# A change to a kernel

A Trainium2 kernel in raw Bass. Each change is traced through the code before it is run; then its result is given, and at the end why.

## The inputs

From the reference program:

~~~python
D_MODEL = 1024
BATCH = 1
SEQ = 256
DEPTH = 1
GRID_W = 64
CTX_LEN = 256
NA_HEADS = 8
NA_HEAD_DIM = 64
NA_WIDTH = NA_HEADS * NA_HEAD_DIM
NA_KH = 8
NA_KW = 16
DN_HEADS = 8
DN_DK = 64
DN_DV = 64
DN_QK_W = DN_HEADS * DN_DK
DN_WIDTH = DN_HEADS * DN_DV
DN_CONV_W = 2 * DN_QK_W + DN_WIDTH
DN_CHUNK = 64
CONV_K = 3
ROPE_BASE = 10000.0
EPS = 1e-6
PROJ_WIDTH = 4 * NA_WIDTH + DN_CONV_W + DN_WIDTH + 4 * DN_HEADS + 2 * D_MODEL
DEPTH_2 = 2
CHUNK = 64
SGU_GROUPS = 4
SGU_GROUP_DIM = 64
SGU_WIDTH = SGU_GROUPS * SGU_GROUP_DIM
SGU_BLOCK = 128
RET_HEADS = 4
RET_KDIM = 64
RET_VDIM = 64
POOL_WINDOWS = (2, 4, 8, 16)
POOL_GROUP_DIM = 64
POOL_WIDTH = 4 * POOL_GROUP_DIM
MLA_HEADS = 4
MLA_Q_RANK = 256
MLA_KV_RANK = 128
MLA_NOPE_DIM = 64
MLA_ROPE_DIM = 32
MLA_V_DIM = 64
Q_BLOCK = 128
N_BRANCH = 4
BRANCH_WIDTH = 256
D_FF = 2816
PLE_DIM = 256
ALPHA = (2 * DEPTH_2) ** 0.25
BETA = (8 * DEPTH_2) ** -0.25
LN_EPS = 1e-5
RMS_EPS = 1e-6
GN_EPS = 1e-5
IN_COLS = sum(IN_SIZES)
def setup_inputs(seed=0):
    out = dict(first_inputs(seed))
    for name, value in second_inputs(seed + 1).items():
        if name != "x":
            out[name + "_2"] = value
    return out
def setup_inputs(seed=0):
    import zlib
    import numpy as np
    out = dict(_drawn_inputs(seed))
    spreads = {}
    factors = {'ctx': 4.095,
     'mod_b': 8.0,
     'norm_w': 8.0,
     'na_q_norm': 8.0,
     'na_k_norm': 8.0,
     'na_rpb': 8.0,
     'dn_A_log': 2.939,
     'dn_norm_w': 8.0,
     'sgu_ln_g_2': 8.0,
     'sgu_ln_b_2': 8.0,
     'sgu_b_2': 3.332,
     'pool_scale_2': 5.162,
     'mla_q_norm_2': 8.0,
     'mla_kv_norm_2': 8.0}
    for name, (base, spread) in spreads.items():
        noise = np.random.default_rng([zlib.crc32(name.encode()), seed]).standard_normal(out[name].shape)
        drawn = base * np.exp(spread * noise) if base else spread * noise
        out[name] = jnp.asarray(drawn.astype(out[name].dtype))
    for name, factor in factors.items():
        out[name] = (out[name] * factor).astype(out[name].dtype)
    return out
~~~

## The kernel

This version passes the check below. Parts that the changes do not touch are left out, as marked.

~~~python
import concourse.bass as bass
from concourse import mybir
from contextlib import ExitStack
import numpy as np
P = 128
T = 256
D = 1024
KD = D // P
LAYERS = 2
FF = 2816
FK = FF // P
FB = FF // 256
H1, HD = 8, 64
RING = 4
SLOT = 4 * 512
ALPHA = (2 * LAYERS) ** 0.25
NEG = -1e30
CONST = {}
_at = 0
for _name, _width in [("ident", P), ("ones", P), ("upper_incl", P), ("lower_incl", P), ("upper", P), ("lower", P),
                      ("inv_freq", 48)]:
    CONST[_name] = (_at, _width)
    _at += _width
CONST_COMMON = _at
# ... lines 25 to 27 left out
CONST_FIRST = _at
# ... lines 29 to 33 left out
CONST_COLS = _at
# ... lines 35 to 38 left out
    PAR1[_name] = (_at, _width)
    _at += _width
PAR1_COLS = _at
PAR2 = {}
_at = 0
for _name, _width in [("sgu_g", 256), ("sgu_b", 256), ("pool_scale", 256), ("q_norm", 256), ("kv_norm", 128),
                      ("sgu_bias", 4), ("pool_w", 256), ("sgu_w", 512), ("w_uq", 768), ("w_ukv", 512), ("pT", 512)]:
    PAR2[_name] = (_at, _width)
    _at += _width
PAR2_COLS = _at
SLOTS_1 = 12 + 24 + 1 + 2 + 2 + 4
SLOTS_L = 2 * FB + FB + 25 + 4 + 4 + 5 + 3 * FB
HALVES = 2
SPLIT_FFN = 3 * FB
SPLIT_SLOTS = []
for _layer in range(LAYERS):
    _at = SLOTS_1 + _layer * SLOTS_L
    for _first, _count in ((0, SPLIT_FFN), (SPLIT_FFN + 33, 4), (SPLIT_FFN + 38, SPLIT_FFN)):
        SPLIT_SLOTS += range(_at + _first, _at + _first + _count)
SPLIT_L = len(SPLIT_SLOTS) // LAYERS
def build(nc, stream, const, const_2, par1, par2, ln_params, rpb_bands, x_in, ctx_in, positions, out):
# ... lines 60 to 62 left out
    ALU = mybir.AluOpType
    ACT = mybir.ActivationFunctionType
    AX = mybir.AxisListType.X
    ctx = ExitStack()
    with ctx:
        def sb(name, cols, dt=f32):
            return ctx.enter_context(nc.sbuf_tensor(name, [P, cols], dt))
        sems = {}
        def S(name):
            if name not in sems:
                sems[name] = ctx.enter_context(nc.semaphore(name))
            return sems[name]
# ... lines 75 to 81 left out
        psum = ctx.enter_context(nc.psum_tensor("psum", [P, 8 * 512], f32))
        def carve(at, *dims):
            n = int(np.prod(dims))
            v = arena[:, at:at + n]
            if len(dims) == 1:
                return v
            if len(dims) == 2:
                return v.rearrange("p (a b) -> p a b", b=dims[1])
            return v.rearrange("p (a b c) -> p a b c", b=dims[1], c=dims[2])
        def rounded(name, at, *dims):
            n = int(np.prod(dims))
            v = nc.alloc_sbuf_tensor_at(name, [P, n], f32r, offset=arena_at + 4 * at, align_bytes=32)
            if len(dims) == 1:
                return v[:, :]
            return v[:, :].rearrange("p (a b) -> p a b", b=dims[1])
        small_at = [0]
        def tiny(*dims):
            n = int(np.prod(dims))
            v = small[:, small_at[0]:small_at[0] + n]
            small_at[0] += n
            assert small_at[0] <= 1360
            if len(dims) == 2:
                v = v.rearrange("p (a b) -> p a b", b=dims[1])
            if len(dims) == 3:
                v = v.rearrange("p (a b c) -> p a b c", b=dims[1], c=dims[2])
            return v
        def K(name, a=0, b=None):
            at, width = CONST[name] if name in CONST else CONST_2[name]
            return cst[:, at + a:at + (width if b is None else b)]
        def P1(name, a=0, b=None):
            at, width = PAR1[name]
            return pr1[:, at + a:at + (width if b is None else b)]
        ident = K("ident")
        xtok = carve(0, 2, D)
# ... lines 116 to 127 left out
        Z = 24576
# ... lines 129 to 134 left out
        U = [Z, Z + 8192]
# ... lines 136 to 147 left out
        bias = carve(Z, 2, 8, 256)
# ... lines 149 to 151 left out
        pT = carve(Z + 8192, 2, 512)
# ... lines 153 to 182 left out
        xT = carve(2048, KD, T)
        xT_hi = rounded("xT_hi", 2048, KD, T)
        xT_lo = rounded("xT_lo", 33024, KD, T)
# ... lines 186 to 191 left out
        lnp = carve(11776, 6, D)
        pr2 = carve(17920, PAR2_COLS)
# ... lines 194 to 197 left out
        V = 4096
# ... lines 199 to 201 left out
        RP = carve(V + 2048, 4, 384)
# ... lines 203 to 210 left out
        mpT = carve(V + 1024, 2, 384)
        merged = carve(38464, 2, D)
        ple = carve(21760, 2, D)
        ytmp = carve(21760 + 8192 - 0, 2, 512)
        rot = carve(V + 3584, 2, 512)
        half_out = carve(9728, 2, D)
        gtmp = carve(V + 4608, 256)
        dtmp = dntok[:, 2, 0:512]
        cs2 = tiny(2, 2, 48)
        posf = tiny(2)
        ang = tiny(2, 48)
        turns = tiny(2, 48)
        small_at[0] = 0
        css2 = tiny(2, 2)
        kpe = tiny(2, 32)
        rt4 = tiny(4, 64)
        cr = tiny(2, 2)
        st6 = tiny(2, 12)
        mv2 = tiny(2, 2)
        rst = tiny(2, 2)
# ... lines 231 to 235 left out
        def changing(x, d, lev):
            v = x.rearrange("p h (g x s) -> p h g x s", x=2, s=2 ** lev)
            return v[:, :, :, d, :]
# ... lines 239 to 242 left out
        def bank(b):
            return psum[:, b * 512:(b + 1) * 512]
        def take(eng, name):
            b, use = groups[name]
            eng.wait_ge(full[b], use + 1)
            return bank(b), empty[b]
        def moved(eng, name):
            b, use = groups[name]
            eng.wait_ge(empty[b], use + 1)
        def summed(eng, name):
            b, use = groups[name]
            eng.wait_ge(full[b], use + 1)
        block = ctx.enter_context(nc.Block())
        @block.tensor
        def _(pe):
            state = {"slot": 0, "owed": 0, "split": 0}
            def open_bank(name):
                n = len(groups)
                b, use = n % 8, n // 8
                groups[name] = (b, use)
                if use:
                    pe.wait_ge(empty[b], use)
                return bank(b), full[b]
            def owe(ins, sem=None):
                if sem is not None:
                    ins.then_inc(sem, 1)
                elif state["owed"]:
                    ins.then_inc(S("slots_used"), state["owed"])
                    state["owed"] = 0
            def mm(o, lhsT, rhs, first=True, last=True, sem=None):
                owe(nc.tensor.matmul(o, lhsT, rhs, start=first, stop=last), sem)
            def tr(o, i, sem=None):
                owe(nc.tensor.transpose(o, i, ident), sem)
            def weights():
                s = state["slot"]
                pe.wait_ge(S(f"slot{s % RING}_loaded"), 16 * (s // RING + 1))
                state["slot"] += 1
                return ring[:, (s % RING) * SLOT:(s % RING + 1) * SLOT]
            def chunks(n, width=512, keep=False):
                per = SLOT // width if width == 512 else n
                held = []
                def chunk(k):
                    while len(held) <= k // per:
                        if held and not keep:
                            state["owed"] += 1
                        held.append(weights())
                    return held[k // per][:, (k % per) * width:(k % per + 1) * width]
                def done():
                    state["owed"] += len(held) if keep else 1
                return chunk, done
            def gemm(name, lhs, tiles, nk, width=512, source=None):
                w, done = source or chunks(nk, width)
                outs = [open_bank((name, t)) for t in tiles]
                for k in range(nk):
                    for t, (o, sem) in zip(tiles, outs):
                        mm(o[:, 0:width], lhs[:, k, t * P:(t + 1) * P], w(k), k == 0, k == nk - 1,
                           sem if k == nk - 1 else None)
                if source is None:
                    done()
            def split_chunks():
                held = []
                def chunk(k):
                    if len(held) <= k // 4:
                        state["owed"] += bool(held)
                        held.append(state["split"])
                        assert SPLIT_SLOTS[state["split"]] == state["slot"]
                        state["slot"] += 1
                        state["split"] += 1
                        held_half[0] = 0
                    j = held[k // 4]
                    if held_half[0] <= k % 4 // 2:
                        held_half[0] = k % 4 // 2 + 1
                        pe.wait_ge(S("w_lo_done"), 2 * j + held_half[0])
                    at = slice(k % 4 * 512, (k % 4 + 1) * 512)
                    return w_hi[:, j % HALVES, at], w_lo[:, j % HALVES, at]
                held_half = [0]
                def done():
                    state["owed"] += 1
                return chunk, done
            def split_gemm(name, hi, lo, tiles, nk, source=None, base=0):
                w, done = source or split_chunks()
                outs = [open_bank((name, t)) for t in tiles]
                for k in range(nk):
                    for t, (o, sem) in zip(tiles, outs):
                        wh, wl = w(base + k)
                        at = slice(t * P, (t + 1) * P)
                        mm(o, hi[:, k, at], wh, k == 0, False)
                        mm(o, hi[:, k, at], wl, False, False)
                        mm(o, lo[:, k, at], wh, False, k == nk - 1, sem if k == nk - 1 else None)
                if source is None:
                    done()
# ... lines 334 to 349 left out
            def dn_transpose(c):
                pe.wait_ge(S("conv_act"), c + 1)
                o, sem = open_bank(("dnt", c))
                for t in range(4):
                    tr(o[:, t * P:(t + 1) * P], cact[:, c % 2, t * P:(t + 1) * P], sem if t == 3 else None)
# ... lines 355 to 398 left out
            def two(name, n, d, body, parity=False):
                for half in range(2):
                    o, sem = open_bank((name, n, d, half))
                    for i in range(4):
                        body(2 * i + half if parity else 4 * half + i, o[:, i * P:(i + 1) * P], sem if i == 3 else None)
# ... lines 404 to 418 left out
                    def kk(h, o, sem):
                        r = slice(64 * (h % 2), 64 * (h % 2) + 64)
                        mm(o, dkT[r, h // 2, t * P:(t + 1) * P], kbT[d][r, h // 2, :], sem=sem)
# ... lines 422 to 457 left out
                        def kq(h, o, sem):
                            r = slice(64 * (h % 2), 64 * (h % 2) + 64)
                            mm(o, dkT[r, h // 2, t * P:(t + 1) * P], dqT[r, h // 2, t * P:(t + 1) * P], sem=sem)
# ... lines 461 to 507 left out
            def na_scores(i):
                t, h = divmod(i, 8)
                r = slice(64 * (h % 2), 64 * (h % 2) + 64)
                o, sem = open_bank(("nas", i))
                mm(o, naqT[r, h // 2, t * P:(t + 1) * P], nakT[r, h // 2, :], sem=sem)
# ... lines 513 to 516 left out
            for i in range(18):
# ... lines 518 to 524 left out
                if i >= 2:
# ... lines 526 to 528 left out
                    for k in range(4):
                        mm(o[:, 0:64], pT[:, (i - 2) % 2, k * P:(k + 1) * P], nav[:, k, h * 64:(h + 1) * 64],
                           k == 0, k == 3, sem if k == 3 else None)
            def to_features(name, src, ready, count=2):
                pe.wait_ge(S(ready), count)
                for q in range(4):
                    o, sem = open_bank((name, q))
                    for j in range(2):
                        for t in range(2):
                            k = 2 * q + j
                            tr(o[:, (2 * j + t) * P:(2 * j + t + 1) * P], src(t, k), sem if j and t else None)
# ... lines 540 to 559 left out
            def ffn(L, f):
                def hidden(cb):
                    for t in range(2):
                        moved(pe, ((f"up{L}{f}", cb), t))
                    o, sem = open_bank((f"hT{L}{f}", cb))
                    for j in range(2):
                        for t in range(2):
                            tr(o[:, (2 * j + t) * P:(2 * j + t + 1) * P], hh[:, cb % 2, t, j * P:(j + 1) * P],
                               sem if j and t else None)
                for cb in range(FB):
                    split_gemm((f"up{L}{f}", cb), xT_hi, xT_lo, [0, 1], KD)
                    if cb:
                        hidden(cb - 1)
                hidden(FB - 1)
                for cb in range(FB):
                    moved(pe, (f"hT{L}{f}", cb))
                source = split_chunks()
                for cb in range(2):
                    split_gemm((f"down{L}{f}", cb), hfT_hi, hfT_lo, [0, 1], FK, source, cb * FK)
                source[1]()
            for L in range(LAYERS):
                def x_features(which):
                    to_features(f"xT{L}{which}", lambda t, k: xtok[:, t, k * P:(k + 1) * P], f"x{L}{which}")
                    for q in range(4):
                        moved(pe, (f"xT{L}{which}", q))
                x_features(0)
                ffn(L, 1)
                x_features(1)
                for b in range(4):
                    gemm((f"in{L}", b), xT, [0, 1], KD)
                gemm((f"in{L}", 4), xT, [0, 1], KD, 160)
                gemm((f"g{L}", 0), xT, [0, 1], KD)
                gemm((f"g{L}", 1), xT, [0, 1], KD)
                pe.wait_ge(S(f"sgu{L}"), 2)
                pe.wait_ge(S(f"par{L}_in"), 16)
                for t in range(2):
# ... lines 596 to 639 left out
                    mm(o, cT[:, 2, t * P:(t + 1) * P], par("w_ukv"), sem=sem)
# ... lines 641 to 646 left out
                           par("pool_w")[0:64, g * 64:(g + 1) * 64], sem=sem if g == 3 else None)
# ... lines 648 to 669 left out
                def mla_scores(h):
                    o, sem = open_bank((f"ms{L}", h))
                    mm(o[:, 0:P], mqT[0:96, h, 0:P], mkT[0:96, h, 0:P])
                    mm(o[:, P:384], mqT[0:96, h, P:T], mkT[0:96, h, :], sem=sem)
                def mla_probs(h):
                    pe.wait_ge(S(f"mP{L}"), h + 1)
                    o, sem = open_bank((f"mpT{L}", h))
                    for k in range(3):
                        tr(o[:, k * P:(k + 1) * P], msc[:, h % 2, k * P:(k + 1) * P], sem if k == 2 else None)
                def mla_out(h):
                    moved(pe, (f"mpT{L}", h))
                    o, sem = open_bank((f"mo{L}", h))
                    mm(o[:, 0:64], mpT[:, h % 2, 0:P], mv[:, 0, h * 64:(h + 1) * 64])
                    mm(o[:, 64:128], mpT[:, h % 2, P:T], mv[:, 0, h * 64:(h + 1) * 64], True, False)
                    mm(o[:, 64:128], mpT[:, h % 2, T:384], mv[:, 1, h * 64:(h + 1) * 64], False, True, sem)
# ... lines 685 to 710 left out
                for q in range(4):
                    moved(pe, (f"mgT{L}", q))
                for cb in range(2):
                    gemm((f"wo{L}", cb), yT, [0, 1], KD)
                x_features(2)
                for cb in range(2):
                    split_gemm((f"pg{L}", cb), xT_hi, xT_lo, [0, 1], KD)
                source = chunks(4)
                pTv = par("pT").rearrange("p (k t) -> p k t", t=T)
                for cb in range(2):
                    gemm((f"pp{L}", cb), pTv, [0, 1], 2, source=(lambda k, c=cb: source[0](2 * c + k), None))
                source[1]()
                ffn(L, 2)
            assert state["slot"] == SLOTS_1 + LAYERS * SLOTS_L, state
        @block.sync
        def _(sp):
            sp.dma_start(pr1[:, :], par1).then_inc(S("par_first_in"), 16)
            for s in range(SLOTS_1 + LAYERS * SLOTS_L):
                if s >= RING:
                    sp.wait_ge(S("slots_used"), s - RING + 1)
                sp.dma_start(ring[:, (s % RING) * SLOT:(s % RING + 1) * SLOT], stream[s, :, :])\
                  .then_inc(S(f"slot{s % RING}_loaded"), 16)
        @block.gpsimd
        def _(pool):
            pool.dma_start(xtok, x_in.rearrange("(t p) f -> p t f", p=P)).then_inc(S("x_in"), 16)
            pool.dma_start(ctxtok, ctx_in.rearrange("(t p) f -> p t f", p=P)).then_inc(S("ctx_in"), 16)
            pool.dma_start(cst[:, 0:CONST_FIRST], const).then_inc(S("const_in"), 16)
            pool.dma_start(pos_i[:, :], positions).then_inc(S("pos_in"), 16)
            pool.wait_ge(S("const_in"), 16)
            mul = lambda o, a, b: nc.gpsimd.tensor_tensor(o, a, b, ALU.mult)
            pool.wait_ge(S("g_ready"), 1)
            pool.wait_ge(S("qk_ready"), 1)
            pool.wait_ge(S("beta"), 1)
            summed(pool, ("g1_3", 1))
            for n in range(4):
                for d in range(2):
                    t = ORDER[d][n]
                    if n:
                        summed(pool, ("Y6", n - 1, d))
                        summed(pool, ("VN", n - 1, d))
                        summed(pool, ("SU", n - 1, d))
                    mask = K("lower") if d == 0 else K("upper")
                    mul(gm[d][:, :, :], lg[:, t, d * 8:d * 8 + 8].unsqueeze(2).to_broadcast([P, 8, P]),
                        mask.unsqueeze(1).to_broadcast([P, 8, P])).then_inc(S("gm"), 1)
                    kv = dntok[:, t, 512:1024].rearrange("p (h e) -> p h e", e=64)
                    mul(Rr[d].rearrange("p (h e) -> p h e", e=64), kv,
                        beta[:, t, d * 8:d * 8 + 8].unsqueeze(2).to_broadcast([P, 8, 64])).then_inc(S("kb"), 1)
                    if n < 3:
                        if n == 0 and d == 0:
                            moved(pool, "gc")
                        mul(kdec[d].rearrange("p (h e) -> p h e", e=64), kv,
                            egc[:, t, 16 + d * 8:24 + d * 8].unsqueeze(2).to_broadcast([P, 8, 64]))\
                            .then_inc(S("kdec"), 1)
            pool.wait_ge(S("odn"), 4)
            for t in range(2):
                for r in range(2):
                    row = 2 * t + r
                    pool.dma_start(bias[64 * r:64 * r + 64, t, :, :], rpb_bands[:, :, (3 - row) * 64:(7 - row) * 64])\
                        .then_inc(S("bias_in"), 16)
            parted = [0]
            def part(upto):
                while parted[0] < upto:
                    j = parted[0]
                    s = SPLIT_SLOTS[j] % RING
                    for i in range(2):
                        pool.wait_ge(S("w_hi_done"), 2 * j + i + 1)
                        at = i * SLOT // 2, (i + 1) * SLOT // 2
                        nc.gpsimd.tensor_tensor(w_lo[:, j % HALVES, at[0]:at[1]],
                                                ring[:, s * SLOT + at[0]:s * SLOT + at[1]],
                                                w_hi[:, j % HALVES, at[0]:at[1]].bitcast(f32), ALU.subtract)\
                            .then_inc(S("w_lo_done"), 1)
                    parted[0] += 1
            for L in range(LAYERS):
                if L:
                    part(L * SPLIT_L + 1)
                    pool.wait_ge(S(f"x{L}0"), 2)
                else:
                    pool.wait_ge(S("x00"), 2)
                    pool.dma_start(cst[:, CONST_COMMON:CONST_COLS], const_2).then_inc(S("const2_in"), 16)
                pool.dma_start(lnp, ln_params[L, :].rearrange("(a b) -> a b", b=D).partition_broadcast(P))\
                    .then_inc(S(f"ln{L}_in"), 16)
                pool.dma_start(pr2, par2[L, :, :]).then_inc(S(f"par{L}_in"), 16)
                part((L + 1) * SPLIT_L)
        @block.scalar
        def _(act):
            chain = [0]
            def note(ins):
                chain[0] += 1
                ins.then_inc(S("act_chain"), 1)
            def link(ins):
                note(ins)
                act.wait_ge(S("act_chain"), chain[0])
            A = nc.scalar.activation
            def copy(o, i):
                return A(o, i, ACT.Copy)
            def by128(ps):
                return ps.rearrange("p (a b) -> p a b", b=P)
            def evacuate(name, o, view=None):
                ps, free = take(act, name)
                copy(o, ps if view is None else view(ps)).then_inc(free, 1)
            act.wait_ge(S("par_first_in"), 16)
            A(silu_c[:, :, :], P1("c").rearrange("p (k c) -> p k c", c=2), ACT.Silu).then_inc(S("silu_c"), 1)
# ... lines 813 to 817 left out
            act.wait_ge(S("eps"), 3)
            A(rs1[:, 0:4], ss1[:, 0:4], ACT.Sqrt, bias=eps6, scale=1.0 / D).then_inc(S("rs1"), 1)
            act.wait_ge(S("modv"), 1)
            for k in range(KD):
# ... lines 822 to 828 left out
            def to_tokens(c):
                evacuate(("dnt", c), dntok[:, :, c * P:(c + 1) * P], by128)
# ... lines 831 to 906 left out
            act.wait_ge(S("on"), 1)
            A(on, hn[:, 0:2, 0:8], ACT.Sqrt, bias=eps6, scale=1.0 / 64).then_inc(S("on2"), 1)
            for q in range(4):
                evacuate(("o1T", q), oT[:, 2 * q:2 * q + 2, :], lambda ps: ps.rearrange("p (a b) -> p a b", b=T))
# ... lines 911 to 916 left out
            A(cs2[:, :, 1, :], ang, ACT.Sin).then_inc(S("sincos"), 1)
            A(cs2[:, :, 0, :], turns, ACT.Sin, bias=half_pi, scale=-1.0).then_inc(S("sincos"), 1)
            def root(name, count, o, i, eps, scale=1.0):
                act.wait_ge(S(name), count)
                A(o, i, ACT.Sqrt, bias=eps, scale=scale).then_inc(S(name + "_root"), 1)
            def ffn(L, f):
                for cb in range(FB + 1):
                    if cb < FB:
                        for t in range(2):
                            if cb >= 2:
                                moved(act, ((f"up{L}{f}", cb - 2), t))
                            ps, _ = take(act, ((f"up{L}{f}", cb), t))
                            A(hs[:, cb % 2, t, :], ps[:, 0:256], ACT.Silu).then_inc(S(f"silu{L}{f}"), 1)
                    if cb:
                        ps, _ = take(act, (f"hT{L}{f}", cb - 1))
                        copy(hfT_hi[:, 2 * cb - 2:2 * cb, :], by256(ps)).then_inc(S(f"hT_hi{L}{f}"), 1)
                for cb in range(2):
                    for t in range(2):
                        ps, free = take(act, ((f"down{L}{f}", cb), t))
                        A(half_out[:, t, cb * 512:(cb + 1) * 512], ps, ACT.Copy, scale=0.5).then_inc(free, 1)
            def norm_root(L, which):
                for t in range(2):
                    root(f"var{L}{which}", t + 1, rst[:, t, 0:1], mv2[:, t, 1:2], eps5)
            for L in range(LAYERS):
                def x_features(which):
                    for q in range(4):
                        if which == 1:
                            evacuate((f"xT{L}{which}", q), xT[:, 2 * q:2 * q + 2, :], by256)
                        else:
                            ps, _ = take(act, (f"xT{L}{which}", q))
                            copy(xT_hi[:, 2 * q:2 * q + 2, :], by256(ps)).then_inc(S(f"xT_hi{L}{which}"), 1)
                x_features(0)
                ffn(L, 1)
                norm_root(L, 1)
                x_features(1)
                for t in range(2):
                    ps, free = take(act, ((f"in{L}", 0), t))
# ... lines 954 to 974 left out
                def gate(b):
                    for t in range(2):
                        ps, free = take(act, ((f"g{L}", b), t))
                        A(gates[:, t, b * 512:(b + 1) * 512], ps, ACT.Sigmoid).then_inc(free, 1)
# ... lines 979 to 982 left out
                for q in range(2):
                    ps, free = take(act, (f"pl{L}", q))
                    copy(plT[0:64, 2 * q:2 * q + 2, :], by256(ps)[0:64]).then_inc(free, 1)
                gate(2)
                for t in range(2):
# ... lines 988 to 1005 left out
                def exps(h):
                    act.wait_ge(S(f"mmx{L}"), h + 1)
                    for t, (a, b) in enumerate(((0, P), (P, 384))):
                        ins = A(msc[:, h % 2, a:b], msc[:, h % 2, a:b], ACT.Exp, bias=mmx[:, h % 2, t:t + 1],
                                accum_out=msum[:, h, t:t + 1])
                    ins.then_inc(S(f"mP{L}"), 1)
                def probs(h):
                    if h >= 2:
                        summed(act, (f"mo{L}", h - 2))
                    evacuate((f"mpT{L}", h), mpT[:, h % 2, :], lambda ps: ps[:, 0:384])
# ... lines 1016 to 1037 left out
        def _(dve):
            chain = [0]
            def note(ins):
                chain[0] += 1
                ins.then_inc(S("dve_chain"), 1)
            def link(ins):
                note(ins)
                dve.wait_ge(S("dve_chain"), chain[0])
            V_ = nc.vector
            def mul(o, a, b):
                return V_.tensor_tensor(o, a, b, ALU.mult)
            def add(o, a, b):
                return V_.tensor_tensor(o, a, b, ALU.add)
            def sub(o, a, b):
                return V_.tensor_tensor(o, a, b, ALU.subtract)
            def heads(v, e=64):
                return v.rearrange("p (h e) -> p h e", e=e)
            def wide(v, e):
                return v.unsqueeze(2).to_broadcast([v.shape[0], v.shape[1], e])
            def over(v, n):
                return v.unsqueeze(1).to_broadcast([v.shape[0], n, v.shape[1]])
# ... lines 1059 to 1159 left out
            def halves(name, n, d, body, parity=False):
                for half in range(2):
                    ps, free = take(dve, (name, n, d, half))
                    body(slice(half, 8, 2) if parity else slice(4 * half, 4 * half + 4), ps.rearrange("p (a b) -> p a b", b=P)).then_inc(free, 1)
            for n in range(4):
# ... lines 1165 to 1174 left out
                def coupling(lev, d):
                    lm = "level_f" if d == 0 else "level_b"
                    if lev > 1:
                        summed(dve, (f"Y{lev - 1}", n, d))
                    else:
                        dve.wait_ge(S("Xt0"), 2 * n + d + 1)
                    mul(gm[d], Lt[d], over(K(lm, lev * P, (lev + 1) * P), 8)).then_inc(S("Bt"), 1)
# ... lines 1182 to 1191 left out
                for d in range(2):
# ... lines 1193 to 1195 left out
                    R = heads(Rr[d])
# ... lines 1197 to 1286 left out
            for br in range(2):
                for cb in range(2):
                    for t in range(2):
# ... lines 1290 to 1294 left out
                        else:
# ... lines 1296 to 1299 left out
                            note(ins)
                            dve.wait_ge(S("dve_chain"), chain[0])
            V_.tensor_scalar(nmx, rs1[:, 0:2], 0.0, None, ALU.mult).then_inc(S("m1"), 2)
            moved(dve, ("gbc", 1))
            for cb in range(2):
# ... lines 1305 to 1317 left out
            def head(upto):
                while headed[0] < upto:
                    j = headed[0]
                    slot = SPLIT_SLOTS[j]
                    dve.wait_ge(S(f"slot{slot % RING}_loaded"), 16 * (slot // RING + 1))
                    if j >= HALVES:
                        dve.wait_ge(S("slots_used"), SPLIT_SLOTS[j - HALVES] + 1)
                    for i in range(2):
                        at = (slot % RING) * SLOT + i * SLOT // 2
                        V_.tensor_copy(w_hi[:, j % HALVES, i * SLOT // 2:(i + 1) * SLOT // 2],
                                       ring[:, at:at + SLOT // 2]).then_inc(S("w_hi_done"), 1)
                    headed[0] += 1
            def x_features(L, which):
                for q in range(4):
                    ps, free = take(dve, (f"xT{L}{which}", q))
                    dve.wait_ge(S(f"xT_hi{L}{which}"), q + 1)
                    hi = xT_hi[:, 2 * q:2 * q + 2, :]
                    sub(xT_lo[:, 2 * q:2 * q + 2, :], by256(ps), hi.bitcast(f32)).then_inc(free, 1)
            def layer_norm(L, which, nxt, ahead=0):
                g, b = lnp[:, 2 * which - 2, :], lnp[:, 2 * which - 1, :]
                for t in range(2):
                    for half in range(2):
                        link(V_.bn_stats(st6[:, t, 6 * half:6 * half + 6], xtok[:, t, half * 512:(half + 1) * 512]))
                    V_.bn_aggr(mv2[:, t, :], st6[:, t, :]).then_inc(S(f"var{L}{which}"), 1)
                head(ahead)
                for t in range(2):
                    dve.wait_ge(S(f"var{L}{which}_root"), t + 1)
                    link(V_.reciprocal(rst[:, t, 0:1], rst[:, t, 0:1]))
                    xs = xtok[:, t, :]
                    link(V_.tensor_scalar(xs, xs, mv2[:, t, 0:1], rst[:, t, 0:1], ALU.subtract, ALU.mult))
                    link(mul(xs, xs, g))
                    add(xs, xs, b).then_inc(S(nxt), 1)
                dve.wait_ge(S(nxt), 2)
            def ffn(L, f, j):
                def hidden_lo(cb):
                    ps, free = take(dve, (f"hT{L}{f}", cb))
                    dve.wait_ge(S(f"hT_hi{L}{f}"), cb + 1)
                    hi = hfT_hi[:, 2 * cb:2 * cb + 2, :]
                    sub(hfT_lo[:, 2 * cb:2 * cb + 2, :], by256(ps), hi.bitcast(f32)).then_inc(free, 1)
                for cb in range(FB):
                    head(j + 2 * cb + 4)
                    for t in range(2):
                        if cb >= 2:
                            summed(dve, (f"hT{L}{f}", cb - 2))
                        dve.wait_ge(S(f"silu{L}{f}"), 2 * cb + t + 1)
                        ps, free = take(dve, ((f"up{L}{f}", cb), t))
                        mul(hh[:, cb % 2, t, :], ps[:, 256:512], hs[:, cb % 2, t, :]).then_inc(free, 1)
                    if cb:
                        hidden_lo(cb - 1)
                hidden_lo(FB - 1)
                head(j + SPLIT_FFN)
                for cb in range(2):
                    for t in range(2):
                        moved(dve, ((f"down{L}{f}", cb), t))
                        xs = xtok[:, t, cb * 512:(cb + 1) * 512]
                        link(V_.scalar_tensor_tensor(xs, xs, ALPHA, half_out[:, t, cb * 512:(cb + 1) * 512],
                                                     ALU.mult, ALU.add))
                        if f == 2:
                            link(add(xs, xs, ple[:, t, cb * 512:(cb + 1) * 512]))
            for L in range(LAYERS):
                par = lambda name: pr2[:, PAR2[name][0]:PAR2[name][0] + PAR2[name][1]]
                head(L * SPLIT_L + 1)
                x_features(L, 0)
                head(L * SPLIT_L + 2)
                ffn(L, 1, L * SPLIT_L)
                dve.wait_ge(S(f"ln{L}_in"), 16)
                dve.wait_ge(S(f"par{L}_in"), 16)
                layer_norm(L, 1, f"x{L}1")
                note(mul(wsgu, par("sgu_w").rearrange("p (g t) -> p g t", t=P), over(K("upper_incl"), 4)))
                for t in range(2):
                    moved(dve, ((f"in{L}", 0), t))
                    link(V_.bn_stats(st6[:, t, 0:6], prj[:, t, 256:512]))
                    V_.bn_aggr(mv2[:, t, :], st6[:, t, 0:6]).then_inc(S(f"sgv{L}"), 1)
                dve.wait_ge(S("sincos"), 2)
                for t in range(2):
# ... lines 1393 to 1412 left out
                for t in range(2):
# ... lines 1414 to 1417 left out
                    V_.scalar_tensor_tensor(prj[:, t, 2048:2176], prj[:, t, 2048:2176], css2[:, t, 1:2],
                                            par("kv_norm"), ALU.mult, ALU.mult).then_inc(S(f"cn{L}"), 1)
                for t in range(2):
                    kr = prj[:, t, 2176:2208]
# ... lines 1422 to 1484 left out
                for h in range(4):
# ... lines 1486 to 1491 left out
                    ins.then_inc(free, 1)
                V_.tensor_scalar(g4, g4, 0.0, None, ALU.mult).then_inc(S(f"y{L}"), 2)
                for n in range(4):
                    for cb in range(2):
# ... lines 1496 to 1509 left out
                for cb in range(2):
                    for t in range(2):
                        ps, free = take(dve, ((f"wo{L}", cb), t))
                        xs = xtok[:, t, cb * 512:(cb + 1) * 512]
                        V_.scalar_tensor_tensor(xs, xs, ALPHA, ps, ALU.mult, ALU.add).then_inc(free, 1)
                        moved(dve, ((f"wo{L}", cb), t))
                j = L * SPLIT_L + SPLIT_FFN
                layer_norm(L, 2, f"x{L}2", j + 2)
                x_features(L, 2)
                head(j + 4 + 2)
                for cb in range(2):
                    for t in range(2):
                        moved(dve, ((f"pg{L}", cb), t))
                        ps, free = take(dve, ((f"pp{L}", cb), t))
                        s = ple[:, t, cb * 512:(cb + 1) * 512]
                        mul(s, s, ps).then_inc(free, 1)
                ffn(L, 2, j + 4)
                layer_norm(L, 3, f"x{L + 1}0", (L + 1) * SPLIT_L + 1 if L + 1 < LAYERS else 0)
        @block.sync
        def _(sp):
            sp.wait_ge(S(f"x{LAYERS}0"), 2)
            sp.dma_start(out.rearrange("(t p) f -> p t f", p=P), xtok).then_inc(S("out_done"), 16)
            sp.wait_ge(S("out_done"), 16)
ORDER = [[2, 3, 0, 1], [3, 2, 1, 0]]
DN_SCALE = 64 ** -0.5
TWO_PI = [6.28125, 0.0019350051879882812, 3.019916050561733e-07]
def stream_of(pieces):
# ... lines 1537 to 1547 left out
    return slots
def column_blocks(w, width=512):
    return [w[k:k + P, c:c + width] for c in range(0, w.shape[1], width) for k in range(0, w.shape[0], P)]
def up_blocks(w):
    return [np.concatenate([w[k:k + P, c:c + 256], w[k:k + P, FF + c:FF + c + 256]], axis=1)
            for c in range(0, FF, 256) for k in range(0, D, P)]
# ... lines 1554 to 1590 left out
    for name, (at, width) in CONST.items():
        blob[:, at:at + width] = c[name]
    blob_2 = np.zeros((P, CONST_COLS - CONST_COMMON), f)
    for name, (at, width) in CONST_2.items():
        blob_2[:, at - CONST_COMMON:at - CONST_COMMON + width] = c[name]
    return blob, blob_2
def blob_of(layout, cols, parts):
    blob = np.zeros((P, cols), np.float32)
    for name, (at, width) in layout.items():
        blob[:parts[name].shape[0], at:at + width] = parts[name]
    return blob
def chunk_rows(w):
    return w.reshape(-1, P, w.shape[1]).transpose(1, 0, 2).reshape(P, -1)
def layout(x):
# ... lines 1605 to 1612 left out
    for L in range(LAYERS):
# ... lines 1614 to 1620 left out
    col = lambda v: v.reshape(-1, P).T
# ... lines 1622 to 1626 left out
    par2 = np.stack([blob_of(PAR2, PAR2_COLS, {
        "sgu_g": rows(x["sgu_ln_g_2"][L]), "sgu_b": rows(x["sgu_ln_b_2"][L]), "pool_scale": rows(x["pool_scale_2"][L]),
        "q_norm": rows(x["mla_q_norm_2"][L]), "kv_norm": rows(x["mla_kv_norm_2"][L]), "sgu_bias": x["sgu_b_2"][L].T,
        "pool_w": x["pool_w_2"][L].transpose(1, 0, 2).reshape(64, 256),
        "sgu_w": x["sgu_w_2"][L].transpose(2, 0, 1).reshape(P, 512),
        "w_uq": chunk_rows(x["mla_w_uq_2"][L]), "w_ukv": x["mla_w_ukv_2"][L],
        "pT": chunk_rows(np.ascontiguousarray(x["p_2"][L, 0].T))}) for L in range(LAYERS)])
    ln = np.stack([np.concatenate([x[n][L] for n in ("ln1_g_2", "ln1_b_2", "ln2_g_2", "ln2_b_2", "ln3_g_2", "ln3_b_2")])
                   for L in range(LAYERS)])
    rpb = np.zeros((8, 7, 127), np.float32)
    rpb[:, :, 48:79] = x["na_rpb"][0][:, 4:11]
    bands = np.stack([rpb[:, :, 63 - cq:127 - cq].reshape(8, 7 * 64) for cq in range(64)])
    const, const_2 = constants()
    return {
# ... lines 1641 to 1644 left out
def kernel(**inputs):
    import concourse.bacc as bacc
    from concourse.bass_utils import run_bass_kernel_spmd
    arrays = {n: np.ascontiguousarray(a) for n, a in layout({k: np.asarray(v) for k, v in inputs.items()}).items()}
    nc = bacc.Bacc("TRN2", target_bir_lowering=False, num_devices=1, dynamic_dma_scratch_size=4096)
    args = {n: nc.dram_tensor(n, a.shape, mybir.dt.from_np(a.dtype), kind="ExternalInput").ap()
            for n, a in arrays.items()}
    out = nc.dram_tensor("out", (T, D), mybir.dt.float32, kind="ExternalOutput").ap()
    build(nc, out=out, **args)
    r = run_bass_kernel_spmd(nc, [arrays], core_ids=[0])
    return r.results[0]["out"].reshape(1, T, D)
~~~

## The check

Each version is built for the chip and then run in the instruction-level simulator with its race detector on. The run must end, and the outputs must be finite and agree with the reference within bounds. A version can fail by a data race, a semaphore race, a deadlock, NaN or inf, wrong values, a read of memory that it has not written, or a refusal by the build. The simulator fills memory that was never written with NaN and refuses most reads of bytes that still belong to an earlier tile.

## Change 1, to the kernel above

~~~diff
--- before.py
+++ after.py
@@ -42,10 +42,11 @@
 PAR2 = {}
 _at = 0
 for _name, _width in [("sgu_g", 256), ("sgu_b", 256), ("pool_scale", 256), ("q_norm", 256), ("kv_norm", 128),
-                      ("sgu_bias", 4), ("pool_w", 256), ("sgu_w", 512), ("w_uq", 768), ("w_ukv", 512), ("pT", 512)]:
+                      ("sgu_bias", 4), ("pool_w", 256), ("sgu_w", 512), ("w_uq", 768), ("w_ukv", 512), ("pT", 512), ("ln_T", 48)]:
     PAR2[_name] = (_at, _width)
     _at += _width
 PAR2_COLS = _at
+LN_NAMES = ("ln1_g_2", "ln1_b_2", "ln2_g_2", "ln2_b_2", "ln3_g_2", "ln3_b_2")
 SLOTS_1 = 12 + 24 + 1 + 2 + 2 + 4
 SLOTS_L = 2 * FB + FB + 25 + 4 + 4 + 5 + 3 * FB
 HALVES = 2
@@ -214,8 +215,13 @@
         ytmp = carve(21760 + 8192 - 0, 2, 512)
         rot = carve(V + 3584, 2, 512)
         half_out = carve(9728, 2, D)
+        norm_out = half_out
+        xT_sum = carve(33024, KD, T)
         gtmp = carve(V + 4608, 256)
         dtmp = dntok[:, 2, 0:512]
+        def ln_column(L, which, k):
+            at = PAR2["ln_T"][0] + 16 * ((which - 1) % 3) + k
+            return pr2[:, at:at + 1], pr2[:, at + 8:at + 9]
         cs2 = tiny(2, 2, 48)
         posf = tiny(2)
         ang = tiny(2, 48)
@@ -290,10 +296,12 @@
                 def done():
                     state["owed"] += len(held) if keep else 1
                 return chunk, done
-            def gemm(name, lhs, tiles, nk, width=512, source=None):
+            def gemm(name, lhs, tiles, nk, width=512, source=None, pairs=None):
                 w, done = source or chunks(nk, width)
                 outs = [open_bank((name, t)) for t in tiles]
                 for k in range(nk):
+                    if pairs and k % 2 == 0:
+                        moved(pe, (pairs, k // 2))
                     for t, (o, sem) in zip(tiles, outs):
                         mm(o[:, 0:width], lhs[:, k, t * P:(t + 1) * P], w(k), k == 0, k == nk - 1,
                            sem if k == nk - 1 else None)
@@ -319,10 +327,12 @@
                 def done():
                     state["owed"] += 1
                 return chunk, done
-            def split_gemm(name, hi, lo, tiles, nk, source=None, base=0):
+            def split_gemm(name, hi, lo, tiles, nk, source=None, base=0, pairs=None):
                 w, done = source or split_chunks()
                 outs = [open_bank((name, t)) for t in tiles]
                 for k in range(nk):
+                    if pairs and k % 2 == 0:
+                        moved(pe, (pairs, k // 2))
                     for t, (o, sem) in zip(tiles, outs):
                         wh, wl = w(base + k)
                         at = slice(t * P, (t + 1) * P)
@@ -567,7 +577,8 @@
                             tr(o[:, (2 * j + t) * P:(2 * j + t + 1) * P], hh[:, cb % 2, t, j * P:(j + 1) * P],
                                sem if j and t else None)
                 for cb in range(FB):
-                    split_gemm((f"up{L}{f}", cb), xT_hi, xT_lo, [0, 1], KD)
+                    split_gemm((f"up{L}{f}", cb), xT_hi, xT_lo, [0, 1], KD,
+                               pairs=f"xT{L}0" if f == 1 and cb == 0 else None)
                     if cb:
                         hidden(cb - 1)
                 hidden(FB - 1)
@@ -579,14 +590,13 @@
                 source[1]()
             for L in range(LAYERS):
                 def x_features(which):
-                    to_features(f"xT{L}{which}", lambda t, k: xtok[:, t, k * P:(k + 1) * P], f"x{L}{which}")
-                    for q in range(4):
-                        moved(pe, (f"xT{L}{which}", q))
+                    source = xtok if L == 0 and which == 0 else norm_out
+                    to_features(f"xT{L}{which}", lambda t, k: source[:, t, k * P:(k + 1) * P], f"x{L}{which}")
                 x_features(0)
                 ffn(L, 1)
                 x_features(1)
                 for b in range(4):
-                    gemm((f"in{L}", b), xT, [0, 1], KD)
+                    gemm((f"in{L}", b), xT, [0, 1], KD, pairs=None if b else f"xT{L}1")
                 gemm((f"in{L}", 4), xT, [0, 1], KD, 160)
                 gemm((f"g{L}", 0), xT, [0, 1], KD)
                 gemm((f"g{L}", 1), xT, [0, 1], KD)
@@ -714,7 +724,7 @@
                     gemm((f"wo{L}", cb), yT, [0, 1], KD)
                 x_features(2)
                 for cb in range(2):
-                    split_gemm((f"pg{L}", cb), xT_hi, xT_lo, [0, 1], KD)
+                    split_gemm((f"pg{L}", cb), xT_hi, xT_lo, [0, 1], KD, pairs=None if cb else f"xT{L}2")
                 source = chunks(4)
                 pTv = par("pT").rearrange("p (k t) -> p k t", t=T)
                 for cb in range(2):
@@ -782,8 +792,8 @@
                     parted[0] += 1
             for L in range(LAYERS):
                 if L:
-                    part(L * SPLIT_L + 1)
-                    pool.wait_ge(S(f"x{L}0"), 2)
+                    part(L * SPLIT_L + 2)
+                    pool.wait_ge(S(f"x{L}0_tok"), 2)
                 else:
                     pool.wait_ge(S("x00"), 2)
                     pool.dma_start(cst[:, CONST_COMMON:CONST_COLS], const_2).then_inc(S("const2_in"), 16)
@@ -920,6 +930,8 @@
                 act.wait_ge(S(name), count)
                 A(o, i, ACT.Sqrt, bias=eps, scale=scale).then_inc(S(name + "_root"), 1)
             def ffn(L, f):
+                if L or f == 2:
+                    act.wait_ge(S(f"x{L}{2 * f - 2}_tok"), 2)
                 for cb in range(FB + 1):
                     if cb < FB:
                         for t in range(2):
@@ -940,11 +952,16 @@
             for L in range(LAYERS):
                 def x_features(which):
                     for q in range(4):
-                        if which == 1:
-                            evacuate((f"xT{L}{which}", q), xT[:, 2 * q:2 * q + 2, :], by256)
+                        ps, free = take(act, (f"xT{L}{which}", q))
+                        dst, done = (xT, free) if which == 1 else (xT_hi, S(f"xT_hi{L}{which}"))
+                        if L == 0 and which == 0:
+                            copy(dst[:, 2 * q:2 * q + 2, :], by256(ps)).then_inc(done, 1)
                         else:
-                            ps, _ = take(act, (f"xT{L}{which}", q))
-                            copy(xT_hi[:, 2 * q:2 * q + 2, :], by256(ps)).then_inc(S(f"xT_hi{L}{which}"), 1)
+                            for i in range(2):
+                                gain, shift = ln_column(L, which, 2 * q + i)
+                                ins = A(dst[:, 2 * q + i, :], ps[:, i * T:(i + 1) * T], ACT.Identity,
+                                        bias=shift, scale=gain)
+                            ins.then_inc(done, 1)
                 x_features(0)
                 ffn(L, 1)
                 norm_root(L, 1)
@@ -1330,24 +1347,35 @@
             def x_features(L, which):
                 for q in range(4):
                     ps, free = take(dve, (f"xT{L}{which}", q))
+                    value = by256(ps)
+                    if L or which:
+                        value = xT_sum[:, 2 * q:2 * q + 2, :]
+                        for i in range(2):
+                            gain, shift = ln_column(L, which, 2 * q + i)
+                            note(V_.tensor_scalar(value[:, i, :], ps[:, i * T:(i + 1) * T], gain, shift,
+                                                  ALU.mult, ALU.add))
+                        dve.wait_ge(S("dve_chain"), chain[0])
                     dve.wait_ge(S(f"xT_hi{L}{which}"), q + 1)
                     hi = xT_hi[:, 2 * q:2 * q + 2, :]
-                    sub(xT_lo[:, 2 * q:2 * q + 2, :], by256(ps), hi.bitcast(f32)).then_inc(free, 1)
+                    sub(xT_lo[:, 2 * q:2 * q + 2, :], value, hi.bitcast(f32)).then_inc(free, 1)
+            def stats(L, which, t, half):
+                link(V_.bn_stats(st6[:, t, 6 * half:6 * half + 6], xtok[:, t, half * 512:(half + 1) * 512]))
+                if half:
+                    V_.bn_aggr(mv2[:, t, :], st6[:, t, :]).then_inc(S(f"var{L}{which}"), 1)
             def layer_norm(L, which, nxt, ahead=0):
-                g, b = lnp[:, 2 * which - 2, :], lnp[:, 2 * which - 1, :]
-                for t in range(2):
-                    for half in range(2):
-                        link(V_.bn_stats(st6[:, t, 6 * half:6 * half + 6], xtok[:, t, half * 512:(half + 1) * 512]))
-                    V_.bn_aggr(mv2[:, t, :], st6[:, t, :]).then_inc(S(f"var{L}{which}"), 1)
                 head(ahead)
                 for t in range(2):
                     dve.wait_ge(S(f"var{L}{which}_root"), t + 1)
                     link(V_.reciprocal(rst[:, t, 0:1], rst[:, t, 0:1]))
+                    V_.tensor_scalar(norm_out[:, t, :], xtok[:, t, :], mv2[:, t, 0:1], rst[:, t, 0:1],
+                                     ALU.subtract, ALU.mult).then_inc(S(nxt), 1)
+                dve.wait_ge(S(nxt), 2)
+            def tokens(which, nxt):
+                for t in range(2):
                     xs = xtok[:, t, :]
-                    link(V_.tensor_scalar(xs, xs, mv2[:, t, 0:1], rst[:, t, 0:1], ALU.subtract, ALU.mult))
-                    link(mul(xs, xs, g))
-                    add(xs, xs, b).then_inc(S(nxt), 1)
-                dve.wait_ge(S(nxt), 2)
+                    link(mul(xs, norm_out[:, t, :], lnp[:, 2 * which - 2, :]))
+                    add(xs, xs, lnp[:, 2 * which - 1, :]).then_inc(S(nxt + "_tok"), 1)
+                dve.wait_ge(S(nxt + "_tok"), 2)
             def ffn(L, f, j):
                 def hidden_lo(cb):
                     ps, free = take(dve, (f"hT{L}{f}", cb))
@@ -1374,15 +1402,19 @@
                                                      ALU.mult, ALU.add))
                         if f == 2:
                             link(add(xs, xs, ple[:, t, cb * 512:(cb + 1) * 512]))
+                        stats(L, 2 * f - 1, t, cb)
             for L in range(LAYERS):
                 par = lambda name: pr2[:, PAR2[name][0]:PAR2[name][0] + PAR2[name][1]]
                 head(L * SPLIT_L + 1)
                 x_features(L, 0)
                 head(L * SPLIT_L + 2)
+                if L:
+                    tokens(3, f"x{L}0")
                 ffn(L, 1, L * SPLIT_L)
                 dve.wait_ge(S(f"ln{L}_in"), 16)
                 dve.wait_ge(S(f"par{L}_in"), 16)
                 layer_norm(L, 1, f"x{L}1")
+                tokens(1, f"x{L}1")
                 note(mul(wsgu, par("sgu_w").rearrange("p (g t) -> p g t", t=P), over(K("upper_incl"), 4)))
                 for t in range(2):
                     moved(dve, ((f"in{L}", 0), t))
@@ -1513,9 +1545,11 @@
                         xs = xtok[:, t, cb * 512:(cb + 1) * 512]
                         V_.scalar_tensor_tensor(xs, xs, ALPHA, ps, ALU.mult, ALU.add).then_inc(free, 1)
                         moved(dve, ((f"wo{L}", cb), t))
+                        stats(L, 2, t, cb)
                 j = L * SPLIT_L + SPLIT_FFN
                 layer_norm(L, 2, f"x{L}2", j + 2)
                 x_features(L, 2)
+                tokens(2, f"x{L}2")
                 head(j + 4 + 2)
                 for cb in range(2):
                     for t in range(2):
@@ -1525,9 +1559,10 @@
                         mul(s, s, ps).then_inc(free, 1)
                 ffn(L, 2, j + 4)
                 layer_norm(L, 3, f"x{L + 1}0", (L + 1) * SPLIT_L + 1 if L + 1 < LAYERS else 0)
+            tokens(3, f"x{LAYERS}0")
         @block.sync
         def _(sp):
-            sp.wait_ge(S(f"x{LAYERS}0"), 2)
+            sp.wait_ge(S(f"x{LAYERS}0_tok"), 2)
             sp.dma_start(out.rearrange("(t p) f -> p t f", p=P), xtok).then_inc(S("out_done"), 16)
             sp.wait_ge(S("out_done"), 16)
 ORDER = [[2, 3, 0, 1], [3, 2, 1, 0]]
@@ -1630,8 +1665,9 @@
         "pool_w": x["pool_w_2"][L].transpose(1, 0, 2).reshape(64, 256),
         "sgu_w": x["sgu_w_2"][L].transpose(2, 0, 1).reshape(P, 512),
         "w_uq": chunk_rows(x["mla_w_uq_2"][L]), "w_ukv": x["mla_w_ukv_2"][L],
-        "pT": chunk_rows(np.ascontiguousarray(x["p_2"][L, 0].T))}) for L in range(LAYERS)])
-    ln = np.stack([np.concatenate([x[n][L] for n in ("ln1_g_2", "ln1_b_2", "ln2_g_2", "ln2_b_2", "ln3_g_2", "ln3_b_2")])
+        "pT": chunk_rows(np.ascontiguousarray(x["p_2"][L, 0].T)),
+        "ln_T": np.concatenate([col(x[n][L]) for n in LN_NAMES], axis=1)}) for L in range(LAYERS)])
+    ln = np.stack([np.concatenate([x[n][L] for n in LN_NAMES])
                    for L in range(LAYERS)])
     rpb = np.zeros((8, 7, 127), np.float32)
     rpb[:, :, 48:79] = x["na_rpb"][0][:, 4:11]
~~~

### Trace

1. The hunks, in order.
- `PAR2` gains `("ln_T", 48)`; `LN_NAMES` is named.
- `norm_out = half_out` (columns 9728 to 11776). `xT_sum = carve(33024, KD, T)` lies on `xT_lo`. `ln_column` yields two [128,1] views of `pr2`.
- `gemm` and `split_gemm` gain `pairs`, a wait on one transposed bank per two k; the first up, in and pg gemms use it, and PE's `x_features` drops its four `moved` waits and reads `norm_out`, except at L=0, which=0.
- Pool parts one more slot, then waits on `x{L}0_tok`.
- ACT's `ffn` waits on a `_tok` semaphore. ACT's `x_features` applies gain and shift by Identity.
- DVE's `x_features` recomputes the affine from PSUM into `xT_sum`. `stats` moves into the residual loops. `layer_norm` writes `norm_out`; `tokens` writes `xtok`.
- The output DMA waits on `x20_tok`; the host packs `ln_T`.

2. Does the wider `pr2` run into its neighbour? The widths are 256·4+128 = 1152, then 4, 256, 512, 768, 512, 512, giving 3716, plus 48 = 3764. From 17920 that ends at 21684, below `ple = carve(21760, ...)`. The left-out carves are not settled by this, but the printed neighbour is clear.

3. Is `ln_T` indexed correctly? `col(v)` is `v.reshape(-1, P).T`, [128, 8] per vector. Six make 48 columns in the order g1, b1, g2, b2, g3, b3. `16 * ((which - 1) % 3) + k` gives 0, 16, and for which=0 32, which is ln3; `at + 8` is the matching shift. Column k, partition p is feature 128k+p, as in the transposed bank. The indices agree.

4. Which layer's `pr2` does x10 see? It needs layer 0's ln3. Pool overwrites `pr2` only after `pool.wait_ge(S(f"x{L}0_tok"), 2)`. DVE runs `x_features(1, 0)`, waiting on `xT_hi10` up to 4 and thus on ACT's reads, and then `tokens(3, "x10")`. Both engines' reads precede the DMA. For which=1, DVE waits `par{L}_in` before `layer_norm`, PE waits `x{L}1`, and ACT takes PE's banks, so ACT's read is ordered transitively.

5. Can Pool's longer `part(L * SPLIT_L + 2)` deadlock? It needs `w_hi_done` for j = SPLIT_L+1, issued by DVE's `head(L * SPLIT_L + 2)` before `tokens`. That head needs `slots_used` for the last split slot of layer 0. `source[1]()` leaves it owed and the first sem-less transpose of xT10 increments it. Those transposes need only `x10` and banks. DVE's tokens need nothing from Pool. No cycle appears.

6. Do the PE waits still cover `xT`? At k=0, 2, 4, 6, `moved(pe, (pairs, k // 2))` waits for bank q=0..3, which holds features 2q and 2q+1. `free` rises with DVE's last `sub` for which 0 and 2, after ACT's hi copy, and with ACT's second Identity for which 1. The output banks are the two after the four transposed ones, so they differ from them. Every later gemm follows the first in order on PE.

7. Is `norm_out` overwritten too early? ACT writes `half_out` in the down part of `ffn`, behind `x{L}{2f-2}_tok` at 2, so DVE's `tokens` has read it; PE's transposes precede the up banks ACT took. L=0, f=1 has no `norm_out` content. DVE overwrites `half_out` only after its linked residual reads. Whether `prj` or other left-out carves share 9728 to 11776 during `tokens(1, ...)` is not printed.

8. Are the moved statistics sound? Trips are (cb,t) = (0,0), (0,1), (1,0), (1,1). Each residual half is linked, or waited by `moved` for wo, before `bn_stats`. Each bn_stats is linked, and bn_aggr runs at cb=1 when both halves exist. `var` reaches 1 and then 2, matching `t + 1` in `norm_root`. The `norm_out` reads of `mv2` and `rst` finish at `dve.wait_ge(S(nxt), 2)`.

9. Are the operands legal? ACT Identity takes [128,1] bias and scale pointers, as the ScalarE page allows. DVE's `tensor_scalar` has one PSUM input and two f32 pointer scalars. `sub` then reads `xT_sum` and `hi` from SBUF and writes the same bytes as `xT_lo`, element on element, after the wait on the chain. These pass.

10. What orders the new DVE read of the transposed bank against ACT's read? Before the change DVE ran `take`, then `dve.wait_ge(S(f"xT_hi{L}{which}"), q + 1)`, and only then `sub(..., by256(ps), ...)`. ACT had finished with the bank by then. Now, with which=2 or L=1, the order is `take`, then `V_.tensor_scalar(value[:, i, :], ps[:, i * T:(i + 1) * T], ...)` for i=0 and 1, then the chain wait, and only after that the wait on `xT_hi`.

ACT runs `take(act, ...)` on the same `full[b]` count and issues two Identity reads of that `ps`. Nothing lies between the two engines: both are released by the fourth transpose of bank q.

11. First trip by hand, L=0, which=2, q=0. The fourth transpose raises `full[b]`. DVE has left `layer_norm` through the wait on `x02` = 2, which PE also needs before transposing, so DVE is normally already at `take`. ACT has done its second root before that, and its printed next use is this bank. ACT reads columns 0 to 256 of bank b while DVE reads the same 0 to 256, on all four quadrants. For q=1 to 3, DVE's sub for q-1 follows `xT_hi` at q, which orders nothing against ACT's reads of bank q.

Both accesses are reads, so does it matter? The Trainium skill's PSUM page says that ScalarE and VectorE reading one bank and quadrant together collide, reads against reads included, with wrong data and an error, so they must be kept apart by semaphore. The suspicion holds.

12. Does the same occur for which=1? There DVE does not read the bank; ACT alone evacuates it. At L=0, which=0, `value = by256(ps)` is used only after the `xT_hi` wait. The conflict is thus first met at x02, and again at x10 and x12. `hidden_lo` keeps its wait before the PSUM read.

13. Weighing. Values, counts and the `pr2` lifetime close. The fault is an unordered ACT and DVE access to one PSUM bank, which the lost position of the `xT_hi` wait used to prevent. It is expected on every ordinary schedule and is met before the less certain overlap of `norm_out` with unseen carves. The remaining doubt is whether the detector counts two reads as a bank conflict. The forecast is a PSUM bank conflict at layer 0's second norm.

Verdict before the run: it fails with a data race (chance of passing: 27 in 100).

### Result

The version failed with a data race.

~~~text
PsumBankConflict: PSUM bank conflict (core 0): Activation READ(psum) and the earlier DVE READ(psum) both use PSUM bank 6, partitions 0-31, and nothing orders them: the earlier instruction is DVE instruction #734 and engine Activation is only synchronized with DVE instructions through #732.
Prior Instruction I-13007 : DVE TensorScalarPtr out=[dt.float32@arena_set+33280:[[40960, 128], [1, 256]]] in=[dt.float32@psum_set+3328:[[4096, 128], [1, 256]], dt.float32@arena_set+21653:[[40960, 128], [1, 1]], dt.float32@arena_set+21661:[[40960, 128], [1, 1]]] op0=AluOpType.mult reverse0=False op1=AluOpType.add reverse1=False apply_transpose=False is_tensor_scalar_addr=False is_scalar_tensor_tensor=False is_tensor_tensor_scan=False negate_second_output=False  update:S[dve_chain]++1
Current Instruction I-10970 : ACT Activation wait:S[bank6_full]>=70 out=[dt.float32r@xT_hi_49_set:[[2048, 128], [1, 256]]] in=[dt.float32@psum_set+3072:[[4096, 128], [1, 256]], dt.float32@arena_set+21660:[[40960, 128], [1, 1]], dt.float32@arena_set+21652:[[40960, 128], [1, 1]], 0] func=ActivationFunctionType.Identity 
~~~

## Trying a fix

Steps 10 and 11 found this. Bank 6 is q=0 of `xT02`: DVE #734 reads psum 3328 with gain 21653 (i=1), and ACT reads 3072 with scale 21652 (i=0). The `xT_hi` wait must again precede DVE's first read of the bank; `hidden_lo` already does so.

~~~diff
--- before.py
+++ after.py
@@ -1348,4 +1348,5 @@
                 for q in range(4):
                     ps, free = take(dve, (f"xT{L}{which}", q))
+                    dve.wait_ge(S(f"xT_hi{L}{which}"), q + 1)
                     value = by256(ps)
                     if L or which:
@@ -1356,5 +1357,4 @@
                                                   ALU.mult, ALU.add))
                         dve.wait_ge(S("dve_chain"), chain[0])
-                    dve.wait_ge(S(f"xT_hi{L}{which}"), q + 1)
                     hi = xT_hi[:, 2 * q:2 * q + 2, :]
                     sub(xT_lo[:, 2 * q:2 * q + 2, :], value, hi.bitcast(f32)).then_inc(free, 1)
~~~

ACT raises `xT_hi` on the second Identity of each q, so both its reads of the bank end before either DVE `tensor_scalar`, at x02, x10 and x12. No count changes, and ACT needs nothing from DVE between its takes, so no cycle arises. The remaining risk is a hidden second fault: `norm_out` now lives through `tokens(1, ...)`, while left-out carves may use columns 9728 to 11776. The patch likely passes. Chance of passing: 80 in 100.

The patched version passed the check.

The pass confirms that ordering ACT's Identity reads of each transposed bank before DVE's removes the conflict; the patched version was not run on a chip. It cures the fault and gives up the overlap of the two engines' affine steps within a bank. The layer in "`xT02`" is an inference from program order, since the message names none. No other printed read needs the same mend.

## Why change 1 failed

The rule comes from the Trainium skill's PSUM page: ScalarE and VectorE must be ordered on one bank and quadrant, even when both read and their columns differ. In the original kernel DVE read the bank only in `sub(..., by256(ps), ...)`, after the `xT_hi` wait. By the same page, overlapping reads on a chip raise `PSUM_COLLISION` and mostly return wrong data; this kernel was not run there.

The trace in hindsight. The forecast was right. Step 10 decided it by setting the moved `xT_hi` wait against ACT's `take` on the same `full[b]`, and step 11 supplied the rule for two reads.

Step 13 is false in one clause: it says the conflict is met before the possible overlap of `norm_out` with left-out carves, but `tokens(1, ...)`, where step 7 places that overlap, runs in each layer ahead of `x_features(L, 2)`. Step 11 also calls ACT's next use printed, where ACT's calls for `which=2` stand in left-out lines; the message bears the use out.

Step 11 pairs ACT's columns 0 to 256 with DVE's same columns; the reported pair is ACT's 0 to 256 with DVE's 256 to 512, which the step's bank rule covers equally. The sum in step 2 recounts to 3764 and 21684.

The result settles the doubt in step 13: the detector does count two reads. Step 7 left a possible overlap of `norm_out` with left-out carves open; the patched version keeps that placement and passes in the simulator.

To carry over. When a change adds or moves an access of VectorE or ScalarE to a PSUM bank and quadrant that the other engine also uses, check that a wait on completion orders the two accesses, in either direction; disjoint columns and read-only access do not excuse a missing order.
